# A change to a kernel

A Trainium2 kernel in raw Bass. Each change is traced through the code before it is run; then its result is given, and at the end why.

## The inputs

From the reference program:

~~~python
D_MODEL = 1024
BATCH = 1
SEQ = 256
DEPTH = 1
ATTN_HEADS = 8
ATTN_HEAD_DIM = 64
ATTN_WIDTH = ATTN_HEADS * ATTN_HEAD_DIM
MOBA_BLOCK = 256
MOBA_TOP_K = 3
Q_BLOCK = 128
MLSTM_HEADS = 4
MLSTM_HEAD_DIM = 128
MLSTM_WIDTH = MLSTM_HEADS * MLSTM_HEAD_DIM
MLSTM_CHUNK = 128
CONV_WIDTH = 4
FFN_HIDDEN = -(-8 * D_MODEL // (3 * 256)) * 256
NORM_EPS = 1e-6
IN_SPLITS = (ATTN_WIDTH, ATTN_WIDTH, ATTN_WIDTH,
             MLSTM_WIDTH, MLSTM_WIDTH, MLSTM_WIDTH, MLSTM_WIDTH,
             MLSTM_HEADS, MLSTM_HEADS, D_MODEL, D_MODEL)
IN_WIDTH = sum(IN_SPLITS)
kernel_name = 'hybrid_moba_mlstm_swiglu'
_drawn_inputs = setup_inputs
def setup_inputs(seed: int = 0) -> dict:
    key = jax.random.key(seed)
    ks = jax.random.split(key, 16)
    f32 = jnp.float32
    nrm = lambda k, shp: jax.random.normal(k, shp, f32)
    return {
        'x': nrm(ks[0], (BATCH, SEQ, D_MODEL)),
        'mix_norm_g': 1.0 + 0.02 * nrm(ks[1], (DEPTH, D_MODEL)),
        'w_in': nrm(ks[2], (DEPTH, D_MODEL, IN_WIDTH)) * D_MODEL ** -0.5,
        'conv_qk': nrm(ks[3], (DEPTH, CONV_WIDTH, 2 * MLSTM_WIDTH)) * CONV_WIDTH ** -0.5,
        'b_igate': 0.1 * nrm(ks[4], (DEPTH, MLSTM_HEADS)),
        'b_fgate': jnp.linspace(3.0, 6.0, MLSTM_HEADS, dtype=f32)[None, :] + 0.1 * nrm(ks[5], (DEPTH, MLSTM_HEADS)),
        'mlstm_norm_g': 1.0 + 0.02 * nrm(ks[6], (DEPTH, MLSTM_WIDTH)),
        'w_out_attn': nrm(ks[7], (DEPTH, ATTN_WIDTH, D_MODEL)) * ATTN_WIDTH ** -0.5,
        'w_out_mlstm': nrm(ks[8], (DEPTH, MLSTM_WIDTH, D_MODEL)) * MLSTM_WIDTH ** -0.5,
        'w_o': nrm(ks[9], (DEPTH, D_MODEL, D_MODEL)) * D_MODEL ** -0.5,
        'ffn_norm_g': 1.0 + 0.02 * nrm(ks[10], (DEPTH, D_MODEL)),
        'w_ffn_gate': nrm(ks[11], (DEPTH, D_MODEL, FFN_HIDDEN)) * D_MODEL ** -0.5,
        'w_ffn_up': nrm(ks[12], (DEPTH, D_MODEL, FFN_HIDDEN)) * D_MODEL ** -0.5,
        'w_ffn_down': nrm(ks[13], (DEPTH, FFN_HIDDEN, D_MODEL)) * FFN_HIDDEN ** -0.5,
        'final_norm_g': 1.0 + 0.02 * nrm(ks[14], (D_MODEL,)),
    }
def setup_inputs(seed=0):
    import zlib
    import numpy as np
    out = dict(_drawn_inputs(seed))
    spreads = {}
    factors = {'mix_norm_g': 2.738,
     'b_igate': 64.0,
     'mlstm_norm_g': 5.43,
     'ffn_norm_g': 4.402,
     'final_norm_g': 8.265}
    for name, (base, spread) in spreads.items():
        noise = np.random.default_rng([zlib.crc32(name.encode()), seed]).standard_normal(out[name].shape)
        drawn = base * np.exp(spread * noise) if base else spread * noise
        out[name] = jnp.asarray(drawn.astype(out[name].dtype))
    for name, factor in factors.items():
        out[name] = (out[name] * factor).astype(out[name].dtype)
    return out
~~~

## The kernel

This version passes the check below. Parts that the changes do not touch are left out, as marked.

~~~python
from contextlib import ExitStack
import concourse.bass as bass
from concourse import mybir
ALU = mybir.AluOpType
ACT = mybir.ActivationFunctionType
F32 = mybir.dt.float32
F32R = mybir.dt.float32r
BF16 = mybir.dt.bfloat16
P = 128
S = 256
T = S // P
D = 1024
KT = D // P
H_A, D_A = 8, 64
H_M, D_M = 4, 128
W_A, W_M = H_A * D_A, H_M * D_M
CONV = 4
F = 2816
EPS = 1e-6
MASKED = -1e30
LOWEST = -3.0e38
Q_A, K_A, V_A = 0, W_A, 2 * W_A
Q_M = 3 * W_A
K_M, V_M, O_M = Q_M + W_M, Q_M + 2 * W_M, Q_M + 3 * W_M
I_M = Q_M + 4 * W_M
G_A = I_M + 2 * H_M
G_M = G_A + D
CH = 2048
RAW = 3
RING = 6
BLOCKS = [Q_M, K_M, Q_A, K_A, V_A, V_M, O_M, G_A, G_A + 512, G_M, G_M + 512]
FEATURE_MAJOR = 4
GATES = 7
NB = len(BLOCKS)
C_OUT = 2 * NB
C_WO = C_OUT + 4
C_FFN = C_WO + 4
SETS = 3
PLAIN = 5
SUMS = ("T1", "T2", "T3", "T4")
QUARTERS = tuple(slice(D // 4 * n, D // 4 * (n + 1)) for n in range(4))
HALVES = (slice(0, D // 2), slice(D // 2, D))
WARM = 23
AHEAD = 4
def slot_of(c):
    return c % RING
def places():
    names = [("NG", 0), ("NU", 0), ("NG", 1), ("NU", 1), ("dN", 0), ("NG", 2), ("NU", 2)]
    for p in range(SETS):
        if p == 0:
            names += [("T1", p), ("B11", p), ("B22", p), ("dN", 1), ("T2", p), ("B21", p), ("T3", p)]
        else:
            names += [("T1", p), ("B11", p), ("B22", p), ("dA", p - 1), ("T2", p), ("dB", p - 1), ("T3", p), ("B21", p)]
        if p + 1 < SETS:
            names += [("dN", p + 2), ("T4", p), ("NG", p + 3), ("NU", p + 3)]
        else:
            names += [("T4", p), ("dN", p + 2), ("dA", p), ("dB", p)]
    return {name: C_FFN + n for n, name in enumerate(names)}
AT = places()
C_SETS = C_FFN + 4
def lo_place(name, p):
    return 2 * AT[name, p]
def sum_place(name, p):
    return 2 * AT[name, p] - 3
def sum_count(name, p):
    return 2 * p + (1 if name == "T1" else 2)
def grown_count(name, p):
    return 32 * p + (16 if name == "T2" else 32)
SUM_AHEAD = {AT[n, p] - 1: (n, p) for n, p in AT if n in ("T1", "T3")}
FORM = {c: form for form, c in AT.items()}
def landings():
    last = [max(c for c in range(C_SETS) if c % RAW == r) for r in range(RAW)]
    free = [(2 * c, "lo", c + 1) for c in last] + [(2 * C_FFN + 3, "normed", 4)]
    value = [c // RAW + 1 for c in last] + [0]
    where = {}
    def place(name, p, *uses):
        buf = min(range(RAW + 1), key=lambda n: free[n][0])
        value[buf] += 1
        where[name, p] = (buf, 16 * value[buf], *free[buf][1:])
        free[buf] = max((sum_place(n, p), "sum", sum_count(n, p)) if n in SUMS and made else
                        (lo_place(n, p), "lo", AT[n, p] + 1) for n, made in uses)
    for c in range(C_SETS, C_FFN + len(AT)):
        name, p = FORM[c]
        if name == "T1":
            place("B11", p, ("T1", True), ("B11", False))
            place("B12", p, ("T3", True))
            place("B22", p, ("T3", False))
        elif name not in SUMS + ("B11", "B22"):
            place(name, p, (name, False))
    return where
LANDED = landings()
def split_behind(c):
    name, p = FORM[c]
    if (name, p) == ("dN", 0):
        return [c + RING - 1, c + RING]
    if name != "NU":
        return [c + RING] if c + RING in FORM else []
    first = AT["T1", 0]
    if p == 0:
        return [c + RING - 1]
    if p == 1:
        return [first, first + 1]
    return [n for n in (c + RING - 1, c + RING) if n in FORM]
def set_column(p):
    return 768 + 768 * p
def plain_column(n):
    return 256 * n if n < 3 else 1280 + 768 * (n - 3)
def build(nc, x, mix_norm_g, w_in, conv_qk, b_igate, b_fgate, mlstm_norm_g, w_out_attn,
          w_out_mlstm, w_o, ffn_norm_g, w_ffn_gate, w_ffn_up, w_ffn_down, final_norm_g, out):
    x_d = x[0].rearrange("(t p) n -> p t n", p=P)
# ... lines 111 to 118 left out
    with ExitStack() as ctx:
        def sb(name, shape, dt=F32):
            return ctx.enter_context(nc.sbuf_tensor(name, shape, dt))
        def sem(name):
            return ctx.enter_context(nc.semaphore(name))
# ... lines 124 to 128 left out
        yT_hi = sb("yT_hi", [P, 8, S], F32R)
        yT_lo = sb("yT_lo", [P, 8, S], F32R)
        x_sb = sb("x_sb", [P, T * D])
        region_a = sb("region_a", [P, T * D])
        region_b = sb("region_b", [P, T * D])
        v_ml = sb("v_ml", [P, T * H_M * (D_M + 1)])
        at_v_att = nc.sbuf_base
        v_att = sb("v_att", [P, T * W_A])
        o_sb = sb("o_sb", [P, T * W_M])
# ... lines 138 to 143 left out
        hS = nc.alloc_sbuf_tensor_at("hS", [P, 2, 4, 512], F32R, offset=at_w_ml)
        assert nc.sbuf_base - at_w_ml == 2 * 4 * 512 * 4 and at_w_ml - at_v_att == CH * 4
        hid_n = sb("hid_n", [P, 512])
        ident = sb("ident", [P, P])
        gcol = sb("gcol", [P, KT])
        vcol = sb("vcol", [P, 36])
        sumsq = sb("sumsq", [P, 12])
# ... lines 151 to 171 left out
        gate0, up0, gate1, up1 = (region_a[:, 512 * n:512 * (n + 1)] for n in range(4))
# ... lines 173 to 193 left out
        pp = ctx.enter_context(nc.psum_tensor("pp", [P, 4, 512], F32))
        pa = ctx.enter_context(nc.psum_tensor("pa", [P, 4, 512], F32))
        xT = [pa[:, k % 4, k // 4 * S:(k // 4 + 1) * S] for k in range(KT)]
        def score_bank(p, e):
            return pa[:, 2 * (1 - p % 2) + e, :]
        def pT_of(p):
            if p % 2 == 0:
                return pT
            return (region_a, region_b)[p // 2][:, 0:768].rearrange("p (e n) -> p e n", e=2)
        def sums_of(h):
            n = D_M + 1
            if h == H_M - 1:
                return pa[:, 0:2, 2 * n:3 * n]
            return pa[:, (3, 0, 1)[h], 0:2 * n].rearrange("p (t n) -> p t n", t=T)
        va_first = pa[:, :, 384:512]
        def raw_of(buf):
            return w_raw3[:, :] if buf == RAW else w_raw[:, buf, :]
        def form_raw(name, p):
            if name in ("T1", "T2", "T4"):
                return region_b[:, :]
            return raw_of(LANDED["B22" if name == "T3" else name, p][0])
        def plain_banks(n):
            return (pp if n == 1 else pa)[:, 2:4, :]
        def plain_columns(n, name):
            first = slot_of(AT["NG", n]) < slot_of(AT["NU", n])
            return slice(0, 256) if first == (name == "NG") else slice(256, 512)
        def plain_yT(n):
            return 4 + 2 * (n % 2)
        def conv_in(ft):
            return pp[:, ft, 0:S] if ft < 4 else k_in[:, ft - 4, :]
        x_loaded = [sem(f"x_loaded{t}") for t in range(T)]
        gain_loaded = sem("gain_loaded")
# ... lines 226 to 237 left out
        chunk_loaded = [sem(f"chunk_loaded{s}") for s in range(RAW + 1)]
        hi_ready = sem("hi_ready")
        lo_ready = sem("lo_ready")
# ... lines 241 to 327 left out
        w_summed = sem("w_summed")
        w_grown = sem("w_grown")
        part_kept = sem("part_kept")
        part_added = sem("part_added")
        set_silu = sem("set_silu")
        set_prod = sem("set_prod")
        set_turned = sem("set_turned")
        set_hi_set = sem("set_hi_set")
        set_lo_set = sem("set_lo_set")
# ... lines 337 to 361 left out
        def ffn_source(name, p):
            if name in ("B11", "B12", "B21", "B22"):
                half = slice(0, 4) if name in ("B11", "B12") else slice(4, 8)
                return (gate_k if name in ("B11", "B21") else up_k)[:, half, set_column(p):set_column(p) + 512]
            if name in ("NG", "NU"):
                return (gate_k if name == "NG" else up_k)[:, :, plain_column(p):plain_column(p) + 256]
            row = plain_column(p) if name == "dN" else set_column(p) + (256 if name == "dB" else 0)
            return down_k[:, row // P:row // P + 2, :]
        def as_source(ap, src):
            return ap.rearrange("p (k n) -> p k n", n=src.shape[-1])
# ... lines 372 to 410 left out
        def _(pool):
            steps = [0]
            def link(ins):
                steps[0] += 1
                ins.then_inc(pool_step, 1)
                pool.wait_ge(pool_step, steps[0])
# ... lines 417 to 466 left out
            rsqrt(2)
            pool.wait_ge(x2_meansq_set, 1)
            nc.gpsimd.tensor_tensor(rstd[:, 3:4], meansq[:, 3:4], minus_half[:, 0:1], ALU.pow).then_inc(rstd_done, 1)
            def out_rsqrt(t):
                pool.wait_ge(x3_meansq_set[t], 1)
                nc.gpsimd.tensor_tensor(rstd[:, 4 + t:5 + t], meansq[:, 4 + t:5 + t], minus_half[:, 0:1],
                                        ALU.pow).then_inc(rstd_done, 1)
            def grow(name, p, src):
                behind = "T1" if name == "T2" else "T2"
                pool.wait_ge(lo_ready, AT[behind, p] + 1)
                if name == "T4":
                    pool.wait_ge(w_grown, grown_count("T2", p))
                nc.gpsimd.dma_start(as_source(region_b[:, :], src), src, accum_op=ALU.add).then_inc(w_grown, 16)
            for p in range(SETS):
                grow("T2", p, ffn_source("B22", p))
                grow("T4", p, ffn_source("B21", p))
            pool.wait_ge(gain_fin_loaded, 16)
            out_rsqrt(0)
            pool.wait_ge(x3_done[2], 1)
            nc.gpsimd.tensor_tensor(rb_t[:, 1, QUARTERS[0]], x_t[:, 1, QUARTERS[0]], gain_fin[:, QUARTERS[0]], ALU.mult
                                    ).then_inc(gained[2], 1)
            out_rsqrt(1)
        @block.scalar
        def _(act):
            def split_hi(c):
                act.wait_ge(chunk_loaded[c % RAW], 16 * (c // RAW + 1))
                if c >= RING:
                    act.wait_ge(chunk_used, c - RING + 1)
                nc.scalar.activation(w_hi[:, slot_of(c), :], w_raw[:, c % RAW, :], ACT.Copy).then_inc(hi_ready, 1)
            def square(n, h, wait, value):
                act.wait_ge(wait, value)
                if n > 2 or h:
                    act.wait_ge(sumsq_done, 2 * n + h - 4)
                half = slice(512 * h, 512 * (h + 1))
                nc.scalar.activation(o_sb[:, half], x_t[:, n % 2, half], ACT.Square, scale=D ** -0.5,
                                     accum_out=sumsq[:, 2 * n + h:2 * n + h + 1]).then_inc(sumsq_done, 1)
            def turn_hi(e, t, banks):
                for b in range(2):
                    act.wait_ge(turned, 2 * e + b + 1)
                    nc.scalar.activation(hT_hi[:, 4 * b:4 * b + 4, t * P:(t + 1) * P],
                                         banks[b].rearrange("p (k n) -> p k n", k=4), ACT.Copy).then_inc(hT_hi_set, 1)
# ... lines 508 to 518 left out
            def copy_k_in(h):
                act.wait_ge(chunk_used, 3 + h)
                nc.scalar.activation(k_in[:, 2 * h:2 * h + 2, :], pa[:, 2 * h:2 * h + 2, S:2 * S], ACT.Copy
                                     ).then_inc(k_in_rest, 1)
            def copy_rest(c):
                b, h = divmod(c, 2)
                act.wait_ge(chunk_used, c + 1)
                ft = 4 * (b - 2) + 2 * h
                nc.scalar.activation(qk_a[:, ft:ft + 2, :], pp[:, 2 * h:2 * h + 2, S:2 * S], ACT.Copy
                                     ).then_inc(qk_rest, 1)
# ... lines 529 to 535 left out
            def read_gate(b):
                n = b - GATES
                read_block(b, lambda t: (ra_t, rb_t)[n // 2][:, t, 512 * (n % 2):512 * (n % 2 + 1)], ACT.Sigmoid)
# ... lines 539 to 558 left out
            def ya_hi_second():
                act.wait_ge(pv_done, 4)
                nc.scalar.activation(yT_hi[:, 2:4, :], pa[:, 2, :].rearrange("p (f n) -> p f n", f=2), ACT.Copy
                                     ).then_inc(ya_hi_set, 2)
            def norm_half1(t):
                act.wait_ge(rstd_done, t + 1)
                nc.scalar.activation(rb_t[:, t, HALVES[1]], x_t[:, t, HALVES[1]], ACT.Copy, scale=rstd[:, t:t + 1]
                                     ).then_inc(half1_normed, 1)
            def xT_hi(k):
                act.wait_ge(turned, k + 1)
                nc.scalar.activation(hT_hi[:, k, :], xT[k], ACT.Copy, scale=gcol[:, k:k + 1]).then_inc(hT_hi_set, 1)
# ... lines 570 to 695 left out
            turn_hi(7, 1, (pp[:, 0, :], pp[:, 1, :]))
            def form_hi(c):
                name, p = FORM[c]
                if name in ("T1", "T3"):
                    act.wait_ge(w_summed, sum_count(name, p))
                elif name in SUMS:
                    act.wait_ge(w_grown, grown_count(name, p))
                else:
                    act.wait_ge(chunk_loaded[LANDED[name, p][0]], LANDED[name, p][1])
                act.wait_ge(chunk_used, c - RING + 1)
                nc.scalar.activation(w_hi[:, slot_of(c), :], form_raw(name, p), ACT.Copy).then_inc(hi_ready, 1)
            def plain_gate(n):
                act.wait_ge(chunk_used, AT["NU", n] + 1)
                nc.scalar.activation(hid_n[:, :].rearrange("p (t n) -> p t n", t=T),
                                     plain_banks(n)[:, :, plain_columns(n, "NG")], ACT.Silu).then_inc(plain_silu, 1)
            def plain_hi(n):
                act.wait_ge(plain_turned, n + 1)
                f = plain_yT(n)
                nc.scalar.activation(yT_hi[:, f:f + 2, :], pa[:, 3, :].rearrange("p (f n) -> p f n", f=2), ACT.Copy
                                     ).then_inc(plain_hi_set, 1)
            def keep(part, bank, name, p):
                act.wait_ge(chunk_used, AT[name, p] + 1)
                nc.scalar.activation(part, pa[:, bank, :], ACT.Copy).then_inc(part_kept, 1)
            nc.scalar.activation(sum4, pa[:, 0, :], ACT.Copy)
            act.wait_ge(hT_lo_set, 16)
            nc.scalar.activation(sum2, pp[:, 1, :], ACT.Copy).then_inc(h_copied, 1)
            form_hi(C_SETS)
            form_hi(C_SETS + 1)
            for c in range(C_FFN + 1, C_FFN + len(AT)):
# ... lines 725 to 727 left out
                if name == "NU":
                    if p == 1:
                        plain_hi(0)
                    elif p > 2:
                        act.wait_ge(set_turned, p - 2)
                        nc.scalar.activation(yT_hi[:, 0:4, :],
                                             pa[:, 0:2, :].rearrange("p b (f n) -> p (b f) n", f=2), ACT.Copy
                                             ).then_inc(set_hi_set, 1)
                    plain_gate(p)
                    if p == 0:
                        act.wait_ge(h_summed, 4)
                        nc.scalar.activation(hS[:, 0, :, :].rearrange("p f n -> p (f n)"), region_a[:, :], ACT.Copy
                                             ).then_inc(hS_hi_set, 1)
                elif name == "T1":
                    if p == 0:
                        act.wait_ge(hS_lo_set, 1)
                    keep(up1, 1, name, p)
                elif name == "B11":
                    keep(gate0, 0, name, p)
                elif name == "B22":
                    plain_hi(p + 2)
                elif name == "T2":
                    keep(up0, 0, name, p)
                elif name == "T4":
                    act.wait_ge(chunk_used, c + 1)
                    nc.scalar.activation(gate1, pa[:, 0, :], ACT.Silu).then_inc(set_silu, 1)
                elif name == "dN" and p == 0:
                    plain_hi(1)
                for n in split_behind(c):
                    form_hi(n)
                if name == ("B21" if p else "T3"):
                    act.wait_ge(part_added, 3 * p + 3)
                    nc.scalar.activation(gate0, gate0, ACT.Silu).then_inc(set_silu, 1)
            act.wait_ge(set_turned, SETS)
            nc.scalar.activation(yT_hi[:, 0:4, :], pa[:, 0:2, :].rearrange("p b (f n) -> p (b f) n", f=2), ACT.Copy
                                 ).then_inc(set_hi_set, 1)
            def out_square(n, ready, cols):
                act.wait_ge(ready, 1)
                if n:
                    act.wait_ge(x3_squares, n)
                nc.scalar.activation(o_sb[:, 0:cols.stop - cols.start], x_t[:, n // 2, cols], ACT.Square, scale=D ** -0.5,
                                     accum_out=sumsq[:, 8 + n:9 + n]).then_inc(x3_squares, 1)
            def out_scale(t, h, ready, gain_parts):
                act.wait_ge(gained[2 * t + h], gain_parts)
                act.wait_ge(rstd_done, 5 + t)
                nc.scalar.activation(rb_t[:, t, HALVES[h]], rb_t[:, t, HALVES[h]], ACT.Copy, scale=rstd[:, 4 + t:5 + t]
                                     ).then_inc(ready, 1)
# ... lines 775 to 788 left out
        def _(dve):
            steps = [0]
            def link(ins):
                steps[0] += 1
                ins.then_inc(dve_step, 1)
                dve.wait_ge(dve_step, steps[0])
            def split_lo(c):
                dve.wait_ge(hi_ready, c + 1)
                nc.vector.tensor_tensor(w_lo[:, slot_of(c), :], w_raw[:, c % RAW, :],
                                        w_hi[:, slot_of(c), :].bitcast(F32), ALU.subtract).then_inc(lo_ready, 1)
            def turn_lo(e, t, banks):
                for b, bank in enumerate(banks):
                    dve.wait_ge(hT_hi_set, 2 * e + b + 1)
                    part = (slice(None), slice(4 * b, 4 * b + 4), slice(t * P, (t + 1) * P))
                    nc.vector.tensor_tensor(hT_lo[part], bank.rearrange("p (k n) -> p k n", k=4),
                                            hT_hi[part].bitcast(F32), ALU.subtract).then_inc(hT_lo_set, 1)
# ... lines 805 to 817 left out
            def k_in_sum(h):
                dve.wait_ge(k_in_rest, h + 1)
                nc.vector.tensor_tensor(k_in[:, 2 * h:2 * h + 2, :], pa[:, 2 * h:2 * h + 2, 0:S],
                                        k_in[:, 2 * h:2 * h + 2, :], ALU.add).then_inc(k_in_set, 1)
            def qk_sum(c):
                b, h = divmod(c, 2)
                dve.wait_ge(qk_rest, c - 3)
                ft = 4 * (b - 2) + 2 * h
                nc.vector.tensor_tensor(qk_a[:, ft:ft + 2, :], pp[:, 2 * h:2 * h + 2, 0:S], qk_a[:, ft:ft + 2, :],
                                        ALU.add).then_inc(proj_free[h], 1)
            def score_w(h):
                dve.wait_ge(qk_m_done, h + 1)
                if h == 0:
                    dve.wait_ge(w_masked, 2)
                nc.vector.scalar_tensor_tensor(out=wm[:, h, :], in0=pa[:, h, 0:384], scalar=D_M ** -0.5,
                                               in1=wm[:, h, :], op0=ALU.mult, op1=ALU.mult).then_inc(w_ready, 1)
# ... lines 834 to 865 left out
            def ya_lo_second():
                dve.wait_ge(ya_hi_set, 4)
                nc.vector.tensor_tensor(yT_lo[:, 2:4, :], pa[:, 2, :].rearrange("p (f n) -> p f n", f=2),
                                        yT_hi[:, 2:4, :].bitcast(F32), ALU.subtract).then_inc(ya_lo_set, 2)
# ... lines 870 to 906 left out
            def residual(t, n, bank, done, value, ready):
                half = slice(512 * n, 512 * (n + 1))
                dve.wait_ge(done, value)
                nc.vector.tensor_tensor(x_t[:, t, half], bank, x_t[:, t, half], ALU.add).then_inc(ready, 1)
# ... lines 911 to 918 left out
            def xT_lo(k):
                dve.wait_ge(hT_hi_set, k + 1)
                nc.vector.scalar_tensor_tensor(out=hT_lo[:, k, :], in0=xT[k], scalar=gcol[:, k:k + 1],
                                               in1=hT_hi[:, k, :].bitcast(F32), op0=ALU.mult, op1=ALU.subtract
                                               ).then_inc(hT_lo_set, 1)
# ... lines 924 to 1116 left out
            nc.vector.tensor_tensor(sum1, pp[:, 0, :], sum2, ALU.subtract).then_inc(h_summed, 1)
            nc.vector.tensor_tensor(sum3, sum4, pp[:, 0, :], ALU.subtract).then_inc(h_summed, 1)
            dve.wait_ge(h_summed, 1)
            nc.vector.tensor_tensor(sum2, sum1, sum4, ALU.subtract).then_inc(h_summed, 1)
            dve.wait_ge(h_summed, 3)
            nc.vector.tensor_tensor(sum4, pa[:, 1, :], sum2, ALU.add).then_inc(h_summed, 1)
            def form_sum(name, p):
                first, second = ("B11" if name == "T1" else "B22"), "B12"
                dve.wait_ge(chunk_loaded[LANDED[second, p][0]], LANDED[second, p][1])
                if name == "T1":
                    dve.wait_ge(chunk_loaded[LANDED[first, p][0]], LANDED[first, p][1])
                    if p:
                        dve.wait_ge(lo_ready, AT["T4", p - 1] + 1)
                else:
                    dve.wait_ge(lo_ready, AT["B22", p] + 1)
                nc.vector.tensor_tensor(form_raw(name, p), raw_of(LANDED[first, p][0]), raw_of(LANDED[second, p][0]),
                                        ALU.add).then_inc(w_summed, 1)
            def form_lo(c):
                if c in SUM_AHEAD:
                    form_sum(*SUM_AHEAD[c])
                dve.wait_ge(hi_ready, c + 1)
                nc.vector.tensor_tensor(w_lo[:, slot_of(c), :], form_raw(*FORM[c]),
                                        w_hi[:, slot_of(c), :].bitcast(F32), ALU.subtract).then_inc(lo_ready, 1)
            def plain_product(n):
                dve.wait_ge(plain_silu, n + 1)
                hid = hid_n[:, :].rearrange("p (t n) -> p t n", t=T)
                nc.vector.tensor_tensor(hid, plain_banks(n)[:, :, plain_columns(n, "NU")], hid, ALU.mult).then_inc(plain_prod, 1)
            def plain_lo(n):
                dve.wait_ge(plain_hi_set, n + 1)
                f = plain_yT(n)
                nc.vector.tensor_tensor(yT_lo[:, f:f + 2, :], pa[:, 3, :].rearrange("p (f n) -> p f n", f=2),
                                        yT_hi[:, f:f + 2, :].bitcast(F32), ALU.subtract).then_inc(plain_lo_set, 1)
            def set_lo(p):
                dve.wait_ge(set_hi_set, p + 1)
                nc.vector.tensor_tensor(yT_lo[:, 0:4, :], pa[:, 0:2, :].rearrange("p b (f n) -> p (b f) n", f=2),
                                        yT_hi[:, 0:4, :].bitcast(F32), ALU.subtract).then_inc(set_lo_set, 1)
            def join(part, first, second, op, c, kept):
                dve.wait_ge(chunk_used, c + 1)
                dve.wait_ge(part_kept, kept)
                nc.vector.tensor_tensor(part, first, second, op).then_inc(part_added, 1)
            form_lo(C_SETS)
            form_lo(C_SETS + 1)
            for c in range(C_FFN + 1, C_FFN + len(AT)):
# ... lines 1160 to 1162 left out
                if name == "NU":
                    if p == 1:
                        plain_lo(0)
                    elif p > 2:
                        set_lo(p - 3)
                    plain_product(p)
                    if p == 0:
                        dve.wait_ge(hS_hi_set, 1)
                        nc.vector.tensor_tensor(hS[:, 1, :, :].rearrange("p f n -> p (f n)"), region_a[:, :],
                                                hS[:, 0, :, :].rearrange("p f n -> p (f n)").bitcast(F32),
                                                ALU.subtract).then_inc(hS_lo_set, 1)
                elif name == "dN" and p == 0:
                    plain_lo(1)
                elif name == "B22":
                    plain_lo(p + 2)
                elif name == "T3":
                    join(up0, pa[:, 1, :], up0, ALU.subtract, AT["B22", p], 3 * p + 3)
                    join(up1, up1, pa[:, 0, :], ALU.subtract, c, 3 * p + 1)
                    if p == 0:
                        join(gate0, pa[:, 2, :], gate0, ALU.add, AT["B21", p], 3 * p + 2)
                elif name == "B21" and p:
                    join(gate0, pa[:, 2, :], gate0, ALU.add, c, 3 * p + 2)
                elif name == "T4":
                    dve.wait_ge(set_silu, 2 * p + 1)
                    dve.wait_ge(part_added, 3 * p + 1)
                    nc.vector.tensor_tensor(gate0, gate0, up0, ALU.mult).then_inc(set_prod, 1)
                    dve.wait_ge(set_silu, 2 * p + 2)
                    dve.wait_ge(part_added, 3 * p + 2)
# ... lines 1191 to 1228 left out
        def _(pe):
# ... lines 1230 to 1247 left out
            def token_product(o, aT_hi, aT_lo, k, t, w, s, start, stop):
                tok = slice(t * P, (t + 1) * P)
                mm(o, aT_hi[:, k, tok], w_hi[:, s, w], start=start, stop=False)
                mm(o, aT_lo[:, k, tok], w_hi[:, s, w], start=False, stop=False)
                return mm(o, aT_hi[:, k, tok], w_lo[:, s, w], start=False, stop=stop)
# ... lines 1253 to 1489 left out
            def plain(n, t):
                tok = slice(t * P, (t + 1) * P)
                c = AT["NG", n]
                low, high = sorted((slot_of(c), slot_of(c + 1)))
                if n == 0:
                    pe.wait_ge(hT_lo_set, 14 + 2 * t)
                elif t == 0 and n > 2:
                    pe.wait_ge(part_added, 3 * (n - 2))
                elif t == 1 and n > 1:
                    pe.wait_ge(plain_lo_set, n)
                pe.wait_ge(lo_ready, c + 2)
                o = plain_banks(n)[:, t, :]
                for k in range(KT):
                    w = (slice(None), slice(low, high + 1, high - low), slice(256 * k, 256 * (k + 1)))
                    mm(o, hT_hi[:, k, tok], w_hi[w], start=(k == 0), stop=False)
                    mm(o, hT_lo[:, k, tok], w_hi[w], start=False, stop=False)
                    ins = mm(o, hT_hi[:, k, tok], w_lo[w], start=False, stop=(k == KT - 1))
                    if n == 0 and t == 0 and k == 4:
                        turn(rb_t[:, 1], (pp[:, 0, :], pp[:, 1, :]), 2)
                if t == 1:
                    ins.then_inc(chunk_used, 2)
            def plain_turn(n):
                pe.wait_ge(plain_prod, n + 1)
                for f in range(2):
                    for t in range(T):
                        ins = nc.tensor.transpose(pa[:, 3, f * S + t * P:f * S + (t + 1) * P],
                                                  hid_n[:, t * 256 + f * P:t * 256 + (f + 1) * P], ident[:, :])
                ins.then_inc(plain_turned, 1)
            def set_turn(p):
                pe.wait_ge(set_prod, 2 * p + 2)
                for f in range(4):
                    for t, part in enumerate((gate0, gate1)):
                        ins = nc.tensor.transpose(pa[:, f // 2, (f % 2) * S + t * P:(f % 2) * S + (t + 1) * P],
                                                  part[:, f * P:(f + 1) * P], ident[:, :])
                ins.then_inc(set_turned, 1)
            def down(name, p, tiles=(0, 1)):
                c = AT[name, p]
                y = {"dA": 0, "dB": 2, "dN": plain_yT(p)}[name]
                if name == "dN":
                    pe.wait_ge(plain_lo_set, p + 1)
                    if p == 0:
                        pe.wait_ge(h_summed, 4)
                else:
                    pe.wait_ge(set_lo_set, p + 1)
                pe.wait_ge(lo_ready, c + 1)
                for t in tiles:
                    if name == "dN" and p == 0 and t == 1:
                        pe.wait_ge(plain_prod, 2)
                    for k in range(2):
                        for n in range(2):
                            ins = token_product(pp[:, 2 * t + n, :], yT_hi, yT_lo, y + k, t,
                                                slice(1024 * k + 512 * n, 1024 * k + 512 * (n + 1)), slot_of(c),
                                                name == "dN" and p == 0 and k == 0, False)
                if 1 in tiles:
                    ins.then_inc(chunk_used, 1)
            def product(name, p, bank, a_hi, a_lo, start):
                c = AT[name, p]
                s = slot_of(c)
                pe.wait_ge(lo_ready, c + 1)
                o = pa[:, bank, :]
                for k in range(4):
                    w = slice(512 * k, 512 * (k + 1))
                    mm(o, a_hi[:, k, :], w_hi[:, s, w], start=(start and k == 0), stop=False, skip_group_check=True)
                    mm(o, a_lo[:, k, :], w_hi[:, s, w], start=False, stop=False, skip_group_check=True)
                    ins = mm(o, a_hi[:, k, :], w_lo[:, s, w], start=False, stop=(k == 3), skip_group_check=True)
                ins.then_inc(chunk_used, 1)
            def quarter(t, h):
                return tuple(part[:, 4 * h:4 * h + 4, t * P:(t + 1) * P] for part in (hT_hi, hT_lo))
            def summed(n):
                return tuple(hS[:, r, n, :].rearrange("p (k n) -> p k n", k=4) for r in range(2))
# ... lines 1560 to 1568 left out
            for p in range(SETS):
                if p == 0:
                    pe.wait_ge(hS_lo_set, 1)
                else:
                    pe.wait_ge(set_lo_set, p)
                product("T1", p, 1, *summed(0), True)
                product("B11", p, 0, *quarter(0, 0), True)
                plain_turn(p + 2)
                pe.wait_ge(part_kept, 3 * p + 1)
                product("B22", p, 1, *summed(2), False)
                if p == 0:
                    down("dN", 1)
                else:
                    down("dA", p - 1)
                pe.wait_ge(part_kept, 3 * p + 2)
                product("T2", p, 0, *summed(1), False)
                if p == 0:
                    product("B21", p, 2, *quarter(0, 1), True)
                else:
                    down("dB", p - 1)
                pe.wait_ge(part_kept, 3 * p + 3)
                product("T3", p, 0, *summed(3), False)
                if p:
                    product("B21", p, 2, *quarter(0, 1), True)
                if p + 1 < SETS:
                    down("dN", p + 2)
                pe.wait_ge(part_added, 3 * p + 2)
                product("T4", p, 0, *quarter(1, 1), False)
                if p + 1 < SETS:
                    plain(p + 3, 0)
                    set_turn(p)
                    plain(p + 3, 1)
                else:
                    down("dN", p + 2, (0,))
                    set_turn(p)
                    down("dN", p + 2, (1,))
                    down("dA", p)
            c = AT["dB", SETS - 1]
            pe.wait_ge(lo_ready, c + 1)
            for t in range(T):
                for o, start, cols in ((pp[:, 2 * t, :], False, HALVES[0]), (pp[:, 2 * t + 1, :], False, HALVES[1])
                                       ) if t == 0 else (
                        (pp[:, 2, :], False, HALVES[0]), (pp[:, 3, 0:256], False, QUARTERS[2]),
                        (pa[:, 0, 0:256], True, QUARTERS[3])):
                    for k in range(2):
                        ins = token_product(o, yT_hi, yT_lo, 2 + k, t,
                                            slice(1024 * k + cols.start, 1024 * k + cols.stop), slot_of(c),
                                            start and k == 0, k == 1)
                    ins.then_inc(ffn_out_done, 1)
_INS = ['x', 'mix_norm_g', 'w_in', 'conv_qk', 'b_igate', 'b_fgate', 'mlstm_norm_g', 'w_out_attn',
        'w_out_mlstm', 'w_o', 'ffn_norm_g', 'w_ffn_gate', 'w_ffn_up', 'w_ffn_down', 'final_norm_g']
def kernel(**inputs):
# ... lines 1621 to 1625 left out
    for name in _INS:
        a = np.ascontiguousarray(inputs[name])
        arrays[f"in_{name}"] = a
        args.append(nc.dram_tensor(f"in_{name}", a.shape, mybir.dt.from_np(a.dtype), kind="ExternalInput").ap())
    args.append(nc.dram_tensor("out_x", (1, S, D), F32, kind="ExternalOutput").ap())
# ... lines 1631 to 1633 left out
~~~

## The check

Each version is built for the chip and then run in the instruction-level simulator with its race detector on. The run must end, and the outputs must be finite and agree with the reference within bounds. A version can fail by a data race, a semaphore race, a deadlock, NaN or inf, wrong values, a read of memory that it has not written, or a refusal by the build. The simulator fills memory that was never written with NaN and refuses most reads of bytes that still belong to an earlier tile.

## Change 1, to the kernel above

~~~diff
--- before.py
+++ after.py
@@ -35,8 +35,8 @@
 C_OUT = 2 * NB
 C_WO = C_OUT + 4
 C_FFN = C_WO + 4
-SETS = 3
-PLAIN = 5
+SETS = 4
+PLAIN = 3
 SUMS = ("T1", "T2", "T3", "T4")
 QUARTERS = tuple(slice(D // 4 * n, D // 4 * (n + 1)) for n in range(4))
 HALVES = (slice(0, D // 2), slice(D // 2, D))
@@ -47,14 +47,10 @@
 def places():
     names = [("NG", 0), ("NU", 0), ("NG", 1), ("NU", 1), ("dN", 0), ("NG", 2), ("NU", 2)]
     for p in range(SETS):
-        if p == 0:
-            names += [("T1", p), ("B11", p), ("B22", p), ("dN", 1), ("T2", p), ("B21", p), ("T3", p)]
-        else:
-            names += [("T1", p), ("B11", p), ("B22", p), ("dA", p - 1), ("T2", p), ("dB", p - 1), ("T3", p), ("B21", p)]
-        if p + 1 < SETS:
-            names += [("dN", p + 2), ("T4", p), ("NG", p + 3), ("NU", p + 3)]
-        else:
-            names += [("T4", p), ("dN", p + 2), ("dA", p), ("dB", p)]
+        before, after = (("dN", 1), ("dN", 2)) if p == 0 else (("dA", p - 1), ("dB", p - 1))
+        names += [("T1", p), ("B11", p), ("B22", p), ("T2", p), before, ("T3", p)]
+        names += [after, ("B21", p), ("T4", p)] if p + 1 < SETS else [("B21", p), ("T4", p), after]
+    names += [("dA", SETS - 1), ("dB", SETS - 1)]
     return {name: C_FFN + n for n, name in enumerate(names)}
 AT = places()
 C_SETS = C_FFN + 4
@@ -63,10 +59,10 @@
 def sum_place(name, p):
     return 2 * AT[name, p] - 3
 def sum_count(name, p):
-    return 2 * p + (1 if name == "T1" else 2)
-def grown_count(name, p):
-    return 32 * p + (16 if name == "T2" else 32)
-SUM_AHEAD = {AT[n, p] - 1: (n, p) for n, p in AT if n in ("T1", "T3")}
+    return 3 * p + SUMS.index(name) + 1
+def grown(name, p):
+    return name == "T4" and p + 1 < SETS
+SUM_AHEAD = {AT[n, p] - 1: (n, p) for n, p in AT if n in SUMS and not grown(n, p) and (n, p) != ("T1", 0)}
 FORM = {c: form for form, c in AT.items()}
 def landings():
     last = [max(c for c in range(C_SETS) if c % RAW == r) for r in range(RAW)]
@@ -82,9 +78,9 @@
     for c in range(C_SETS, C_FFN + len(AT)):
         name, p = FORM[c]
         if name == "T1":
-            place("B11", p, ("T1", True), ("B11", False))
-            place("B12", p, ("T3", True))
-            place("B22", p, ("T3", False))
+            place("B11", p, ("T3", False))
+            place("B12", p, ("T1", False), ("T2", True))
+            place("B22", p, ("T2", True), ("B22", False))
         elif name not in SUMS + ("B11", "B22"):
             place(name, p, (name, False))
     return where
@@ -102,9 +98,9 @@
         return [first, first + 1]
     return [n for n in (c + RING - 1, c + RING) if n in FORM]
 def set_column(p):
-    return 768 + 768 * p
+    return 256 * PLAIN + 512 * p
 def plain_column(n):
-    return 256 * n if n < 3 else 1280 + 768 * (n - 3)
+    return 256 * n
 def build(nc, x, mix_norm_g, w_in, conv_qk, b_igate, b_fgate, mlstm_norm_g, w_out_attn,
           w_out_mlstm, w_o, ffn_norm_g, w_ffn_gate, w_ffn_up, w_ffn_down, final_norm_g, out):
     x_d = x[0].rearrange("(t p) n -> p t n", p=P)
@@ -131,7 +127,6 @@
         x_sb = sb("x_sb", [P, T * D])
         region_a = sb("region_a", [P, T * D])
         region_b = sb("region_b", [P, T * D])
-        v_ml = sb("v_ml", [P, T * H_M * (D_M + 1)])
         at_v_att = nc.sbuf_base
         v_att = sb("v_att", [P, T * W_A])
         o_sb = sb("o_sb", [P, T * W_M])
@@ -144,6 +139,7 @@
         hS = nc.alloc_sbuf_tensor_at("hS", [P, 2, 4, 512], F32R, offset=at_w_ml)
         assert nc.sbuf_base - at_w_ml == 2 * 4 * 512 * 4 and at_w_ml - at_v_att == CH * 4
         hid_n = sb("hid_n", [P, 512])
+        v_ml = sb("v_ml", [P, T * H_M * (D_M + 1)])
         ident = sb("ident", [P, P])
         gcol = sb("gcol", [P, KT])
         vcol = sb("vcol", [P, 36])
@@ -209,9 +205,9 @@
         def raw_of(buf):
             return w_raw3[:, :] if buf == RAW else w_raw[:, buf, :]
         def form_raw(name, p):
-            if name in ("T1", "T2", "T4"):
+            if name in ("T2", "T4"):
                 return region_b[:, :]
-            return raw_of(LANDED["B22" if name == "T3" else name, p][0])
+            return raw_of(LANDED[{"T1": "B12", "T3": "B11"}.get(name, name), p][0])
         def plain_banks(n):
             return (pp if n == 1 else pa)[:, 2:4, :]
         def plain_columns(n, name):
@@ -219,6 +215,8 @@
             return slice(0, 256) if first == (name == "NG") else slice(256, 512)
         def plain_yT(n):
             return 4 + 2 * (n % 2)
+        def set_yT(p):
+            return 4 * (p % 2)
         def conv_in(ft):
             return pp[:, ft, 0:S] if ft < 4 else k_in[:, ft - 4, :]
         x_loaded = [sem(f"x_loaded{t}") for t in range(T)]
@@ -471,15 +469,11 @@
                 pool.wait_ge(x3_meansq_set[t], 1)
                 nc.gpsimd.tensor_tensor(rstd[:, 4 + t:5 + t], meansq[:, 4 + t:5 + t], minus_half[:, 0:1],
                                         ALU.pow).then_inc(rstd_done, 1)
-            def grow(name, p, src):
-                behind = "T1" if name == "T2" else "T2"
-                pool.wait_ge(lo_ready, AT[behind, p] + 1)
-                if name == "T4":
-                    pool.wait_ge(w_grown, grown_count("T2", p))
+            for p in range(SETS - 1):
+                pool.wait_ge(lo_ready, AT["T2", p] + 1)
+                pool.wait_ge(w_summed, sum_count("T3", p))
+                src = ffn_source("B21", p)
                 nc.gpsimd.dma_start(as_source(region_b[:, :], src), src, accum_op=ALU.add).then_inc(w_grown, 16)
-            for p in range(SETS):
-                grow("T2", p, ffn_source("B22", p))
-                grow("T4", p, ffn_source("B21", p))
             pool.wait_ge(gain_fin_loaded, 16)
             out_rsqrt(0)
             pool.wait_ge(x3_done[2], 1)
@@ -696,10 +690,10 @@
             turn_hi(7, 1, (pp[:, 0, :], pp[:, 1, :]))
             def form_hi(c):
                 name, p = FORM[c]
-                if name in ("T1", "T3"):
+                if grown(name, p):
+                    act.wait_ge(w_grown, 16 * (p + 1))
+                elif name in SUMS:
                     act.wait_ge(w_summed, sum_count(name, p))
-                elif name in SUMS:
-                    act.wait_ge(w_grown, grown_count(name, p))
                 else:
                     act.wait_ge(chunk_loaded[LANDED[name, p][0]], LANDED[name, p][1])
                 act.wait_ge(chunk_used, c - RING + 1)
@@ -713,6 +707,11 @@
                 f = plain_yT(n)
                 nc.scalar.activation(yT_hi[:, f:f + 2, :], pa[:, 3, :].rearrange("p (f n) -> p f n", f=2), ACT.Copy
                                      ).then_inc(plain_hi_set, 1)
+            def set_hi(p):
+                act.wait_ge(set_turned, p + 1)
+                f = set_yT(p)
+                nc.scalar.activation(yT_hi[:, f:f + 4, :], pa[:, 2:4, :].rearrange("p b (f n) -> p (b f) n", f=2), ACT.Copy
+                                     ).then_inc(set_hi_set, 1)
             def keep(part, bank, name, p):
                 act.wait_ge(chunk_used, AT[name, p] + 1)
                 nc.scalar.activation(part, pa[:, bank, :], ACT.Copy).then_inc(part_kept, 1)
@@ -728,11 +727,6 @@
                 if name == "NU":
                     if p == 1:
                         plain_hi(0)
-                    elif p > 2:
-                        act.wait_ge(set_turned, p - 2)
-                        nc.scalar.activation(yT_hi[:, 0:4, :],
-                                             pa[:, 0:2, :].rearrange("p b (f n) -> p (b f) n", f=2), ACT.Copy
-                                             ).then_inc(set_hi_set, 1)
                     plain_gate(p)
                     if p == 0:
                         act.wait_ge(h_summed, 4)
@@ -741,11 +735,17 @@
                 elif name == "T1":
                     if p == 0:
                         act.wait_ge(hS_lo_set, 1)
+                    else:
+                        act.wait_ge(set_prod, 2 * p)
                     keep(up1, 1, name, p)
                 elif name == "B11":
+                    if p:
+                        act.wait_ge(set_turned, p)
                     keep(gate0, 0, name, p)
-                elif name == "B22":
-                    plain_hi(p + 2)
+                    if p == 0:
+                        plain_hi(2)
+                    else:
+                        set_hi(p - 1)
                 elif name == "T2":
                     keep(up0, 0, name, p)
                 elif name == "T4":
@@ -755,12 +755,10 @@
                     plain_hi(1)
                 for n in split_behind(c):
                     form_hi(n)
-                if name == ("B21" if p else "T3"):
+                if name == "B21":
                     act.wait_ge(part_added, 3 * p + 3)
                     nc.scalar.activation(gate0, gate0, ACT.Silu).then_inc(set_silu, 1)
-            act.wait_ge(set_turned, SETS)
-            nc.scalar.activation(yT_hi[:, 0:4, :], pa[:, 0:2, :].rearrange("p b (f n) -> p (b f) n", f=2), ACT.Copy
-                                 ).then_inc(set_hi_set, 1)
+            set_hi(SETS - 1)
             def out_square(n, ready, cols):
                 act.wait_ge(ready, 1)
                 if n:
@@ -1121,16 +1119,25 @@
             dve.wait_ge(h_summed, 3)
             nc.vector.tensor_tensor(sum4, pa[:, 1, :], sum2, ALU.add).then_inc(h_summed, 1)
             def form_sum(name, p):
-                first, second = ("B11" if name == "T1" else "B22"), "B12"
-                dve.wait_ge(chunk_loaded[LANDED[second, p][0]], LANDED[second, p][1])
+                first = {"T1": "B11", "T2": "B22", "T3": "B11", "T4": "B21"}[name]
+                dve.wait_ge(chunk_loaded[LANDED[first, p][0]], LANDED[first, p][1])
+                part = raw_of(LANDED[first, p][0])
                 if name == "T1":
-                    dve.wait_ge(chunk_loaded[LANDED[first, p][0]], LANDED[first, p][1])
+                    dve.wait_ge(chunk_loaded[LANDED["B12", p][0]], LANDED["B12", p][1])
+                    nc.vector.tensor_tensor(form_raw(name, p), part, form_raw(name, p), ALU.add).then_inc(w_summed, 1)
+                elif name == "T2":
+                    dve.wait_ge(w_summed, sum_count("T1", p))
                     if p:
                         dve.wait_ge(lo_ready, AT["T4", p - 1] + 1)
+                    nc.vector.tensor_tensor(form_raw(name, p), part, form_raw("T1", p), ALU.add).then_inc(w_summed, 1)
+                elif name == "T3":
+                    dve.wait_ge(w_summed, sum_count("T2", p))
+                    dve.wait_ge(lo_ready, AT["B11", p] + 1)
+                    nc.vector.tensor_tensor(form_raw(name, p), region_b[:, :], part, ALU.subtract).then_inc(w_summed, 1)
                 else:
-                    dve.wait_ge(lo_ready, AT["B22", p] + 1)
-                nc.vector.tensor_tensor(form_raw(name, p), raw_of(LANDED[first, p][0]), raw_of(LANDED[second, p][0]),
-                                        ALU.add).then_inc(w_summed, 1)
+                    dve.wait_ge(w_summed, sum_count("T3", p))
+                    dve.wait_ge(lo_ready, AT["T2", p] + 1)
+                    nc.vector.tensor_tensor(form_raw(name, p), part, region_b[:, :], ALU.add).then_inc(w_summed, 1)
             def form_lo(c):
                 if c in SUM_AHEAD:
                     form_sum(*SUM_AHEAD[c])
@@ -1148,8 +1155,9 @@
                                         yT_hi[:, f:f + 2, :].bitcast(F32), ALU.subtract).then_inc(plain_lo_set, 1)
             def set_lo(p):
                 dve.wait_ge(set_hi_set, p + 1)
-                nc.vector.tensor_tensor(yT_lo[:, 0:4, :], pa[:, 0:2, :].rearrange("p b (f n) -> p (b f) n", f=2),
-                                        yT_hi[:, 0:4, :].bitcast(F32), ALU.subtract).then_inc(set_lo_set, 1)
+                f = set_yT(p)
+                nc.vector.tensor_tensor(yT_lo[:, f:f + 4, :], pa[:, 2:4, :].rearrange("p b (f n) -> p (b f) n", f=2),
+                                        yT_hi[:, f:f + 4, :].bitcast(F32), ALU.subtract).then_inc(set_lo_set, 1)
             def join(part, first, second, op, c, kept):
                 dve.wait_ge(chunk_used, c + 1)
                 dve.wait_ge(part_kept, kept)
@@ -1163,24 +1171,24 @@
                 if name == "NU":
                     if p == 1:
                         plain_lo(0)
-                    elif p > 2:
-                        set_lo(p - 3)
+                        form_sum("T1", 0)
                     plain_product(p)
-                    if p == 0:
+                    if p == 1:
                         dve.wait_ge(hS_hi_set, 1)
                         nc.vector.tensor_tensor(hS[:, 1, :, :].rearrange("p f n -> p (f n)"), region_a[:, :],
                                                 hS[:, 0, :, :].rearrange("p f n -> p (f n)").bitcast(F32),
                                                 ALU.subtract).then_inc(hS_lo_set, 1)
                 elif name == "dN" and p == 0:
                     plain_lo(1)
-                elif name == "B22":
-                    plain_lo(p + 2)
+                elif name == "B11":
+                    if p == 0:
+                        plain_lo(2)
+                    else:
+                        set_lo(p - 1)
                 elif name == "T3":
                     join(up0, pa[:, 1, :], up0, ALU.subtract, AT["B22", p], 3 * p + 3)
                     join(up1, up1, pa[:, 0, :], ALU.subtract, c, 3 * p + 1)
-                    if p == 0:
-                        join(gate0, pa[:, 2, :], gate0, ALU.add, AT["B21", p], 3 * p + 2)
-                elif name == "B21" and p:
+                elif name == "B21":
                     join(gate0, pa[:, 2, :], gate0, ALU.add, c, 3 * p + 2)
                 elif name == "T4":
                     dve.wait_ge(set_silu, 2 * p + 1)
@@ -1493,8 +1501,6 @@
                 low, high = sorted((slot_of(c), slot_of(c + 1)))
                 if n == 0:
                     pe.wait_ge(hT_lo_set, 14 + 2 * t)
-                elif t == 0 and n > 2:
-                    pe.wait_ge(part_added, 3 * (n - 2))
                 elif t == 1 and n > 1:
                     pe.wait_ge(plain_lo_set, n)
                 pe.wait_ge(lo_ready, c + 2)
@@ -1519,12 +1525,12 @@
                 pe.wait_ge(set_prod, 2 * p + 2)
                 for f in range(4):
                     for t, part in enumerate((gate0, gate1)):
-                        ins = nc.tensor.transpose(pa[:, f // 2, (f % 2) * S + t * P:(f % 2) * S + (t + 1) * P],
+                        ins = nc.tensor.transpose(pa[:, 2 + f // 2, (f % 2) * S + t * P:(f % 2) * S + (t + 1) * P],
                                                   part[:, f * P:(f + 1) * P], ident[:, :])
                 ins.then_inc(set_turned, 1)
             def down(name, p, tiles=(0, 1)):
                 c = AT[name, p]
-                y = {"dA": 0, "dB": 2, "dN": plain_yT(p)}[name]
+                y = {"dA": set_yT(p), "dB": set_yT(p) + 2, "dN": plain_yT(p)}[name]
                 if name == "dN":
                     pe.wait_ge(plain_lo_set, p + 1)
                     if p == 0:
@@ -1569,40 +1575,35 @@
             for p in range(SETS):
                 if p == 0:
                     pe.wait_ge(hS_lo_set, 1)
+                product("T1", p, 1, *summed(0), True)
+                if p:
+                    pe.wait_ge(set_silu, 2 * p)
+                product("B11", p, 0, *quarter(0, 0), True)
+                if p == 0:
+                    plain_turn(2)
                 else:
-                    pe.wait_ge(set_lo_set, p)
-                product("T1", p, 1, *summed(0), True)
-                product("B11", p, 0, *quarter(0, 0), True)
-                plain_turn(p + 2)
+                    set_turn(p - 1)
                 pe.wait_ge(part_kept, 3 * p + 1)
                 product("B22", p, 1, *summed(2), False)
+                pe.wait_ge(part_kept, 3 * p + 2)
+                product("T2", p, 0, *summed(1), False)
                 if p == 0:
                     down("dN", 1)
                 else:
                     down("dA", p - 1)
-                pe.wait_ge(part_kept, 3 * p + 2)
-                product("T2", p, 0, *summed(1), False)
-                if p == 0:
-                    product("B21", p, 2, *quarter(0, 1), True)
-                else:
-                    down("dB", p - 1)
                 pe.wait_ge(part_kept, 3 * p + 3)
                 product("T3", p, 0, *summed(3), False)
-                if p:
-                    product("B21", p, 2, *quarter(0, 1), True)
-                if p + 1 < SETS:
-                    down("dN", p + 2)
+                if p == 0:
+                    down("dN", 2)
+                elif p + 1 < SETS:
+                    down("dB", p - 1)
+                product("B21", p, 2, *quarter(0, 1), True)
                 pe.wait_ge(part_added, 3 * p + 2)
                 product("T4", p, 0, *quarter(1, 1), False)
-                if p + 1 < SETS:
-                    plain(p + 3, 0)
-                    set_turn(p)
-                    plain(p + 3, 1)
-                else:
-                    down("dN", p + 2, (0,))
-                    set_turn(p)
-                    down("dN", p + 2, (1,))
-                    down("dA", p)
+            down("dB", SETS - 2, (0,))
+            set_turn(SETS - 1)
+            down("dB", SETS - 2, (1,))
+            down("dA", SETS - 1)
             c = AT["dB", SETS - 1]
             pe.wait_ge(lo_ready, c + 1)
             for t in range(T):
@@ -1611,7 +1612,7 @@
                         (pp[:, 2, :], False, HALVES[0]), (pp[:, 3, 0:256], False, QUARTERS[2]),
                         (pa[:, 0, 0:256], True, QUARTERS[3])):
                     for k in range(2):
-                        ins = token_product(o, yT_hi, yT_lo, 2 + k, t,
+                        ins = token_product(o, yT_hi, yT_lo, set_yT(SETS - 1) + 2 + k, t,
                                             slice(1024 * k + cols.start, 1024 * k + cols.stop), slot_of(c),
                                             start and k == 0, k == 1)
                     ins.then_inc(ffn_out_done, 1)
~~~

### Trace

1. The diff, in order.
 - Constants: `SETS` 3 to 4, `PLAIN` 5 to 3; `places()` reordered.
 - `sum_count`, `grown`, `SUM_AHEAD`, `landings()`: numbering of `w_summed`, and releases of the four raw buffers.
 - `set_column`, `plain_column`: DRAM columns. `v_ml` is allocated later.
 - `form_raw`: T1 in B12's buffer, T3 in B11's, T2/T4 in `region_b`.
 - `set_yT`: `yT` halves alternate.
 - Pool: one accumulating DMA per set except the last, on `w_grown`.
 - ACT: `form_hi` waits, `set_hi` from `pa[:, 2:4]`, waits on `set_prod` and `set_turned`.
 - DVE: `form_sum` rewritten, `set_lo` moved, `hS` low part moved to NU 1, joins moved.
 - PE: the `plain` wait on `part_added` removed, `set_turn` into banks 2 and 3, sets reordered, last product's `yT` index changed.

2. Columns. Plain parts start at 0, 256, 512; sets at 768, 1280, 1792, 2304, each 512 wide, ending at 2816 = F. dA takes rows from 768+512p, dB 256 further. Every hidden column is covered once.

3. Places, with C_FFN = 30. 30 to 36 are NG0 NU0 NG1 NU1 dN0 NG2 NU2. Set 0: T1 37, B11 38, B22 39, T2 40, dN1 41, T3 42, dN2 43, B21 44, T4 45. Set 1: 46 to 54, with dA0 50 and dB0 52. Set 2: 55 to 63. Set 3: T1 64, B11 65, B22 66, T2 67, dA2 68, T3 69, B21 70, T4 71, dB2 72; then dA3 73, dB3 74. The printed PE loop issues products in this order, and dB2 counts once, at its second tile, so `chunk_used` matches.

4. Do split orders stay contiguous? After 34 and 35: NU0 gives 36, NU1 gives 37, 38, dN0 gives 39, 40, NU2 gives 41, 42, T1 gives 43, and onward c+6. The NG trip is handled in omitted lines (725 to 727 and 1160 to 1162); the printed part is contiguous to 74.

5. Landings by hand. Start: values 12, 11, 11, 0. dN0 takes buffer 1, NG2 3, NU2 2. Set 0: B11 buffer 0 (after lo 34), B12 buffer 1 (lo 35), B22 buffer 3 (lo 36). dN1 takes 2 (lo 37), dN2 takes 1 (sum 2), B21 takes 3 (lo 40). Set 1: B11 buffer 2 (lo 42), B12 buffer 0 (lo 43), B22 buffer 1 (lo 44), dA0 buffer 3 (lo 45), dB0 buffer 0 (sum 5), B21 buffer 1 (lo 49). Last set: B11 buffer 1 (lo 60), B12 3 (lo 61), B22 2 (lo 62), dA2 0 (lo 63), B21 3 (sum 11), dB2 2 (lo 67), dA3 0 (lo 69), dB3 1 (lo 70). Each release precedes its first need: T1 of set 1 is summed before lo of 45 and needs only lo 43. The load issue lines are left out.

6. Do `w_summed` counts match? Order: T1, T2, T3 per set, 3 each; T4 of set 3 is 3·3+4 = 13. T1 of set 0 is excluded from `SUM_AHEAD` and issued at NU1, before `form_lo(37)`. T2 falls ahead of 39, T3 ahead of 41, T1 of set 1 ahead of 45, last T4 ahead of 70. Counts agree.

7. Algebra: T1 = B11+B12, T2 = T1+B22, T3 = T2−B11 = B12+B22, T4 = T2+B21. These are the forms the earlier code made.

8. Is B11's buffer overwritten by T3 too early? `dve.wait_ge(lo_ready, AT["B11", p] + 1)` follows the hi copy, and B11's buffer is released by T3's lo. B12's buffer is released by T2's sum, behind T1's lo on the same engine; the Trainium skill's PSUM page calls the VectorE queue strict FIFO. The RAW links T1→T2→T3 each have a `w_summed` wait.

9. `region_b`: T2's write waits `lo_ready` of the preceding T4. Pool's accumulate waits T2's lo and T3's sum, the two DVE readers. `form_hi` of T4 waits `w_grown` 16, 32, 48. Is the next DMA's increment ordered behind that wait? T4 hi, T4 lo, next T2 sum, next T2 lo, Pool: yes. Set 3's T4 is a DVE sum after T2's lo. The instruction is GpSimd's, the queue that the DMA page requires for accumulation.

10. Bank 0. B11 of set p starts it while T4 of p−1 may still be read. `pe.wait_ge(set_silu, 2 * p)` covers gate1's Silu, the 2p-th increment, since ACT does gate0 at B21 first. T4 itself waits `part_added` 3p+2, meaning up0 and up1 joined. That same wait frees bank 1 for the next T1.

11. Banks 2 and 3. `set_turn(0)` waits `set_prod` 2, behind the gate0 join that read bank 2; bank 3's `plain_lo(2)` was awaited by dN2. `set_turn(1)` follows dA0's `set_lo_set` 1. B21 of set 1 restarts bank 2 after dA0 also. `set_turn(3)` follows dA2's `set_lo_set` 3. The removed `set_lo_set` wait before T1 guarded banks 0 and 1, which no longer hold transposes.

12. `region_a` parts. keep(up1) at T1 waits `set_prod` 2p; keep(gate0) waits `set_turned` p, so the transposes have read gate0 and gate1; gate1's Silu comes later still. Set 0's first keep waits `hS_lo_set`, whose DVE read of `region_a` now sits at NU1.

13. Deadlock at set 1? PE B11 needs set_silu 2, from ACT at T4 (45), which needs PE T4 only. PE `set_turn(0)` needs DVE products at 45, needing Silus 1 and 2. ACT at 46 waits `set_prod` 2, already supplied by then. ACT at 44 first runs `form_hi(50)`; dA0 loads after lo 45, done by DVE at its trip 38. ACT at 39 waits `w_grown` 16: T3's sum runs at DVE trip 36, not later. No cycle. For set 3, `form_hi(71)` at trip 65 needs sum 13, made at DVE trip 64, and B21's load needs sum 11, made at trip 60.

14. `yT`: `set_hi(1)` overwrites 4:8 after dN2; `set_hi(2)` overwrites 0:4 after dB0; `set_hi(3)` overwrites 4:8 after dB1, while dB2 reads 0:4. The final product reads `set_yT(3) + 2 + k` = 6, 7. The last `set_lo` stands in left-out lines. Bank 0 is restarted for the final quarter after `set_prod` 8.

15. `v_ml` (4128 bytes) only changes place; `at_v_att` and `at_w_ml` shift together and the assert holds by differences. Any aliasing of it in left-out lines is unknown.

16. No fault found. The riskiest new access is B11 into bank 0 beside the Silu, closed by `pe.wait_ge(set_silu, 2 * p)`. The remaining doubt is the left-out loader and tail; the forecast is a pass.

Verdict before the run: it passes the check (chance of passing: 84 in 100).

### Result

The version passed the check.

## Why change 1 passed

A near version failed with a data race:

~~~text
RaceCondition: Single-core race (core 0)
WRITE(yT_hi) without proper synchronization with prior op READ(yT_hi) which is PE instruction #1739, but this WRITE is only synchronized with PE instructions through #1733.
Prior Instruction I-3435 :  PE Matmult out=[dt.float32@pp_set+1536:[[2048, 128], [1, 512]]] in=[dt.float32r@w_lo_set+512:[[12288, 128], [1, 512]], dt.float32r@yT_hi_set+640:[[2048, 128], [1, 128]]] start_tensor_calc=False stop_tensor_calc=False tile_size=(128, 128) tile_position=(0, 0) 
[cut]
~~~

From that version to this one:

~~~diff
--- before.py
+++ after.py
@@ -216,4 +216,6 @@
         def plain_yT(n):
             return 4 + 2 * (n % 2)
+        def set_yT(p):
+            return 4 * (p % 2)
         def conv_in(ft):
             return pp[:, ft, 0:S] if ft < 4 else k_in[:, ft - 4, :]
@@ -708,5 +710,6 @@
             def set_hi(p):
                 act.wait_ge(set_turned, p + 1)
-                nc.scalar.activation(yT_hi[:, 0:4, :], pa[:, 2:4, :].rearrange("p b (f n) -> p (b f) n", f=2), ACT.Copy
+                f = set_yT(p)
+                nc.scalar.activation(yT_hi[:, f:f + 4, :], pa[:, 2:4, :].rearrange("p b (f n) -> p (b f) n", f=2), ACT.Copy
                                      ).then_inc(set_hi_set, 1)
             def keep(part, bank, name, p):
@@ -1153,6 +1156,7 @@
             def set_lo(p):
                 dve.wait_ge(set_hi_set, p + 1)
-                nc.vector.tensor_tensor(yT_lo[:, 0:4, :], pa[:, 2:4, :].rearrange("p b (f n) -> p (b f) n", f=2),
-                                        yT_hi[:, 0:4, :].bitcast(F32), ALU.subtract).then_inc(set_lo_set, 1)
+                f = set_yT(p)
+                nc.vector.tensor_tensor(yT_lo[:, f:f + 4, :], pa[:, 2:4, :].rearrange("p b (f n) -> p (b f) n", f=2),
+                                        yT_hi[:, f:f + 4, :].bitcast(F32), ALU.subtract).then_inc(set_lo_set, 1)
             def join(part, first, second, op, c, kept):
                 dve.wait_ge(chunk_used, c + 1)
@@ -1527,5 +1531,5 @@
             def down(name, p, tiles=(0, 1)):
                 c = AT[name, p]
-                y = {"dA": 0, "dB": 2, "dN": plain_yT(p)}[name]
+                y = {"dA": set_yT(p), "dB": set_yT(p) + 2, "dN": plain_yT(p)}[name]
                 if name == "dN":
                     pe.wait_ge(plain_lo_set, p + 1)
@@ -1609,5 +1613,5 @@
                         (pa[:, 0, 0:256], True, QUARTERS[3])):
                     for k in range(2):
-                        ins = token_product(o, yT_hi, yT_lo, 2 + k, t,
+                        ins = token_product(o, yT_hi, yT_lo, set_yT(SETS - 1) + 2 + k, t,
                                             slice(1024 * k + cols.start, 1024 * k + cols.stop), slot_of(c),
                                             start and k == 0, k == 1)
~~~

The place most likely to break is the last set's transposed product landing in `yT_hi`. The PE queue runs `down("dB", SETS - 2, (0,))`, then `set_turn(SETS - 1)`, then `down("dB", SETS - 2, (1,))`. `set_hi(3)` waits only for `set_turned` 4, so it may write while dB2's second token tile is still being read.

`set_yT` keeps this right. `set_hi(3)` writes rows 4 to 7, while dB2 reads rows 2 and 3. The last earlier readers of rows 4 to 7, dA1 and dB1, are issued on the PE before that turn.

The near version wrote `yT_hi[:, 0:4, :]` for every set and read dB from row 2. Its message fits exactly. `yT_hi_set+640` is row 2, token tile 1 (2·256 + 128). `pp_set+1536` is bank 3. `w_lo_set+512` is slot 0, and dB2 is place 72, with 72 % 6 = 0. The read is #1739 and the write is synchronized only through #1733. The printed part of the message does not name the writing instruction; it is likely `set_hi(3)`, with #1733 the last transpose. Six matmuls later is the third product of k = 0, n = 1, which is the `w_lo` one.

The rule comes from the message: a write needs synchronization with the earlier read. `set_lo` had the same overlap on `yT_lo` (no report of it is shown).

On a chip. No chip run of this version is shown, and a pass in the simulator leaves that open.

The trace in hindsight. The forecast was right. Step 14 decided it: `set_hi(3)` takes rows 4:8 while dB2 reads the other half.

Step 14 is false in "dB2 reads 0:4": `set_yT(2) + 2` with two values of k gives rows 2 and 3 only. Step 13's "lo 45" is a `lo_ready` count, as in step 5: place 44 brings it to 45, and `split_behind(38)` is [44], so trip 38 is right.

Step 16 named B11 beside the Silu as the riskiest access, while the near run broke on `yT_hi`.

The pass settles the left-out loader, tail and `v_ml` aliasing of steps 5, 14 and 15 in the simulator only. Step 4 took the NG trip from left-out lines.

To carry over. When a turn is issued between two tiles of a product, so that its wait releases a write to that product's operand buffer, check that the write lands in rows or columns which the later tile does not read, or that it also waits for that tile.
